# A change to a kernel

A Trainium2 kernel in raw Bass. Each change is traced through the code before it is run; then its result is given, and at the end why.

## The inputs

From the reference program:

~~~python
D_MODEL = 1024
BATCH = 1
SEQ = 512
DEPTH = 2
N_A_LAYERS = DEPTH // 2
N_B_LAYERS = DEPTH - N_A_LAYERS
CONV_WIDTH = 3
N_HEADS = 16
HEAD_DIM = D_MODEL // N_HEADS
N_KV_HEADS = 4
GQA_GROUP = N_HEADS // N_KV_HEADS
CMP_BLOCK = 32
CMP_STRIDE = 16
CMP_HIDDEN = 4 * HEAD_DIM
SEL_BLOCK = 64
SEL_TOP = 16
WINDOW = 512
Q_BLOCK = 128
N_EXPERTS = 16
N_GROUPS = 4
EXPERTS_PER_GROUP = N_EXPERTS // N_GROUPS
TOP_K = 2
D_FF_EXPERT = D_MODEL // 2
ALPHA = (2 * DEPTH) ** 0.25
BETA = (8 * DEPTH) ** -0.25
LN_EPS = 1e-5
NEG = -1e30
FORCE = 1e9
kernel_name = "hybrid_shortconv_nsa_yoco_moe"
_drawn_inputs = setup_inputs
def setup_inputs(seed: int = 0) -> dict:
    key = jax.random.key(seed)
    ks = jax.random.split(key, 24)
    f32 = jnp.float32
    D = D_MODEL
    nrm = lambda k, shape, s: jax.random.normal(k, shape, f32) * s
    gate_pattern = jnp.repeat(jnp.array([0.0, 0.0, 1.0, 0.0, 0.0, 1.0], f32), D)
    return {
        "x": nrm(ks[0], (BATCH, SEQ, D), 1.0),
        "c": nrm(ks[1], (BATCH, D), 1.0),
        "ada_w": nrm(ks[2], (DEPTH, D, 6 * D), 0.1 * D ** -0.5),
        "ada_b": gate_pattern[None, :] + nrm(ks[3], (DEPTH, 6 * D), 0.02),
        "ln_g": 1.0 + nrm(ks[4], (DEPTH, 2, D), 0.02),
        "ln_b": nrm(ks[5], (DEPTH, 2, D), 0.02),
        "conv_w_in": nrm(ks[6], (N_A_LAYERS, D, 3 * D), D ** -0.5),
        "conv_w": nrm(ks[7], (N_A_LAYERS, CONV_WIDTH, D), CONV_WIDTH ** -0.5),
        "conv_b": nrm(ks[8], (N_A_LAYERS, D), 0.02),
        "conv_w_out": nrm(ks[9], (N_A_LAYERS, D, D), BETA * D ** -0.5),
        "w_kv": nrm(ks[10], (D, 6 * N_KV_HEADS * HEAD_DIM), D ** -0.5),
        "cmp_pe": nrm(ks[11], (2, CMP_BLOCK, HEAD_DIM), 0.02),
        "cmp_w1": nrm(ks[12], (2, CMP_BLOCK * HEAD_DIM, CMP_HIDDEN), (CMP_BLOCK * HEAD_DIM) ** -0.5),
        "cmp_b1": nrm(ks[13], (2, CMP_HIDDEN), 0.02),
        "cmp_w2": nrm(ks[14], (2, CMP_HIDDEN, HEAD_DIM), CMP_HIDDEN ** -0.5),
        "cmp_b2": nrm(ks[15], (2, HEAD_DIM), 0.02),
        "w_qg": nrm(ks[16], (N_B_LAYERS, D, N_HEADS * HEAD_DIM + 3 * N_HEADS), D ** -0.5),
        "b_g": nrm(ks[17], (N_B_LAYERS, 3 * N_HEADS), 0.02),
        "w_o": nrm(ks[18], (N_B_LAYERS, N_HEADS * HEAD_DIM, D), BETA * (N_HEADS * HEAD_DIM) ** -0.5),
        "router_w": nrm(ks[19], (D, N_EXPERTS), D ** -0.5),
        "router_bias": nrm(ks[20], (N_EXPERTS,), 0.01),
        "w_gu": nrm(ks[21], (DEPTH, N_EXPERTS, D, 2 * D_FF_EXPERT), D ** -0.5),
        "w_down": nrm(ks[22], (DEPTH, N_EXPERTS, D_FF_EXPERT, D), BETA * D_FF_EXPERT ** -0.5),
    }
def setup_inputs(seed=0):
    import zlib
    import numpy as np
    out = dict(_drawn_inputs(seed))
    spreads = {}
    factors = {'cmp_pe': 13.681, 'cmp_b1': 5.288, 'cmp_b2': 4.704, 'b_g': 26.675}
    for name, (base, spread) in spreads.items():
        noise = np.random.default_rng([zlib.crc32(name.encode()), seed]).standard_normal(out[name].shape)
        drawn = base * np.exp(spread * noise) if base else spread * noise
        out[name] = __import__('jax').numpy.asarray(drawn.astype(out[name].dtype))
    for name, factor in factors.items():
        out[name] = (out[name] * factor).astype(out[name].dtype)
    return out
~~~

## The kernel

This version passes the check below. Parts that the changes do not touch are left out, as marked.

~~~python
from contextlib import ExitStack
import concourse.bass as bass
from concourse import mybir
F32 = mybir.dt.float32
F32R = mybir.dt.float32r
BF16 = mybir.dt.bfloat16
U32 = mybir.dt.uint32
ALU = mybir.AluOpType
ACT = mybir.ActivationFunctionType
AX_X = mybir.AxisListType.X
P = 128
BANK = 512
D = 1024
SEQ = 512
DEPTH = 2
KD = D // P
TT = SEQ // P
NH, HD, NKV = 16, 64, 4
GQA = NH // NKV
NCMP, CMP_STRIDE, CMP_BLOCK = 31, 16, 32
NE, NG, EPG, FF = 16, 4, 4, 512
# ... lines 22 to 24 left out
BLK = 2048
NRAW = 6
NSPLIT = 3
# ... lines 28 to 33 left out
def hybrid_trunk(nc, x, c, ada_w, ada_b, ln_g, ln_b, conv_w_in, conv_w, conv_b, conv_w_out,
# ... lines 35 to 49 left out
    B_KV = B_MOE[0] + NE * EBLK
    B_KVG = [B_KV, B_KV + 2, B_KV + 6]
# ... lines 52 to 58 left out
    with ExitStack() as ctx:
# ... lines 60 to 64 left out
        def at(name, shape, dt, offset):
            return nc.alloc_sbuf_tensor_at(name, shape, dt, offset=offset)
# ... lines 67 to 80 left out
            def at(self, value):
                return self.sem, self.base + value
        w_lo_at = place[0]
        raw = new("raw", [P, NRAW, BLK], F32)
        w_lo = at("w_lo", [P, NRAW, BLK], F32R, w_lo_at)
        w_hi_at = place[0]
        w_hi = new("w_hi", [P, NSPLIT, BLK], F32R)
        KB = 1024
# ... lines 89 to 94 left out
        ident = new("ident", [P, P], F32)
# ... lines 96 to 109 left out
        mod_cols = new("mod_cols", [P, 6, KD], F32)
# ... lines 111 to 113 left out
        xt = at("xt", [P, TT, D], F32, X0)
        z = at("z", [P, 4, SEQ + 2], F32, X0)
        ct = at("ct", [P, 4, SEQ], F32, X0 + 4 * (SEQ + 2) * 4)
        u_hi = at("u_hi", [P, KD, SEQ], F32R, U0)
        u_lo = at("u_lo", [P, KD, SEQ], F32R, U0 + 16 * KB)
        u_t = at("u_t", [P, KD, SEQ], F32, U0 + 16 * KB)
# ... lines 120 to 135 left out
        bank = [ctx.enter_context(nc.psum_tensor(f"bank{i}", [P, BANK], F32)) for i in range(8)]
        raw_in = [sem(f"raw_in{i}") for i in range(NRAW)]
        hi_done, lo_done, blk_used = sem("hi_done"), sem("lo_done"), sem("blk_used")
# ... lines 139 to 149 left out
        x_full = sem("x_full")
# ... lines 151 to 166 left out
        def row_free(eng, *keys):
            for key in keys:
                eng.sem_inc(row_used[row_slot(key)], 1)
# ... lines 170 to 183 left out
        def mm3(o, lh, ll, rh, rl, start, stop):
            nc.tensor.matmul(o, lh, rl, start=start, stop=False)
            nc.tensor.matmul(o, ll, rh, start=False, stop=False)
            return nc.tensor.matmul(o, lh, rh, start=False, stop=stop)
# ... lines 188 to 244 left out
        def pro_load(sp, n):
            h, v, part = n // 4, (SC1, SH1)[n // 2 % 2], n % 2
# ... lines 247 to 251 left out
        def pro_macs(dve, n):
            h, v, part = n // 4, n // 2 % 2, n % 2
            a = acc[:, v, h * BANK:(h + 1) * BANK]
            dve.wait_ge(*pro_in[n % 4].at(16 * (n // 4 + 1)))
            for kk in range(4):
# ... lines 257 to 259 left out
                else:
                    dve.wait_ge(*pro_mac.at(4 * n + kk))
# ... lines 262 to 292 left out
        def pro_copy_act(act):
            for k in range(4, KD):
                act.wait_ge(*pro_turned.at(k + 1))
                nc.scalar.activation(u_t[:, k, :], bank[4 + k % 4][:], ACT.Copy).then_inc(pro_act.sem, 1)
        def pro_parts_act(act, h):
            for k in range(4 * h, 4 * h + 4):
# ... lines 299 to 306 left out
                nc.scalar.activation(u_t[:, k, :], src, ACT.Copy, scale=acol[:, k:k + 1]).then_inc(pro_act.sem, 1)
# ... lines 308 to 321 left out
        def ada_loads(pool, s, j):
# ... lines 323 to 330 left out
            pool.dma_start((s.accs[0:1, n % s.n_acc, :] if s.bias is None else s.bias[0:1, :]), ada_b[l:l + 1, v * D:(v + 1) * D]).then_inc(s.bias_in.sem, 16)
# ... lines 332 to 377 left out
        def mod_sums(pe, s, j, banks):
# ... lines 379 to 382 left out
            for h in range(2):
                m = nc.tensor.matmul(banks[h][0:1, :], ones_col[:, 0:1],
                                     s.accs[:, n % s.n_acc, h * BANK:(h + 1) * BANK], start=True, stop=True)
            m.then_inc(s.summed.sem, 1)
        def mod_rows(act, s, j, banks):
# ... lines 388 to 391 left out
            dst = s.row[0:1, n % s.n_acc, :] if s.bias is None else s.row[0:1, :]
            for h in range(2):
                nc.scalar.activation(dst[:, h * BANK:(h + 1) * BANK], banks[h][0:1, :],
                                     ACT.Copy).then_inc(s.row_made.sem, 1)
        class Turn:
            def __init__(self, ready=None, banks=(4, 5, 6, 7), split=True):
                self.banks = banks
                self.ready = ready or Count("turn_ready", TT)
                self.turned = Count("turn_turned", 2 * TT)
                self.hi, self.lo = Count("turn_hi", 2 * TT), Count("turn_lo", 2 * TT * split)
        def turn_pe(pe, s, src, i):
            pe.wait_ge(*s.ready.at(i + 1))
            for h in range(2):
                n = 2 * i + h
                if n >= 4:
                    pe.wait_ge(*s.lo.at(n - 3))
                for q in range(4):
                    t = nc.tensor.transpose(bank[s.banks[n % 4]][:, q * P:(q + 1) * P],
                                            src[:, (4 * h + q) * P:(4 * h + q + 1) * P], ident[:])
                t.then_inc(s.turned.sem, 1)
        def turn_act(act, s, dst_hi, i):
            for h in range(2):
                n = 2 * i + h
                act.wait_ge(*s.turned.at(n + 1))
                nc.scalar.activation(dst_hi[:, 4 * h:4 * h + 4, i * P:(i + 1) * P],
                                     bank[s.banks[n % 4]][:].rearrange("p (k t) -> p k t", k=4),
                                     ACT.Copy).then_inc(s.hi.sem, 1)
        def turn_pe_plain(pe, s, src, i):
            pe.wait_ge(*s.ready.at(i + 1))
            for h in range(2):
                n = 2 * i + h
                if n >= 4:
                    pe.wait_ge(*s.hi.at(n - 3))
                for q in range(4):
# ... lines 426 to 459 stand in the diff
                n = 2 * i + h
                dve.wait_ge(*s.hi.at(n + 1))
                part = (slice(None), slice(4 * h, 4 * h + 4), slice(i * P, (i + 1) * P))
                nc.vector.tensor_tensor(dst_lo[part], bank[s.banks[n % 4]][:].rearrange("p (k t) -> p k t", k=4),
                                        dst_hi[part].bitcast(F32), ALU.subtract).then_inc(s.lo.sem, 1)
        def modulate(dve, s, l, sc, sh, i):
            if i == 0:
                wait_row(dve, ("mod", l, sc))
                wait_row(dve, ("mod", l, sh))
            if i >= 2:
                dve.wait_ge(*s.turned.at(2 * (i - 1)))
            u = us[:, i % 2, :]
            m = nc.vector.scalar_tensor_tensor(out=u, in0=row(("mod", l, sc)), scalar=1.0, in1=xt[:, i, :],
                                               op0=ALU.add, op1=ALU.mult)
            link(dve, dve_n, dve_step, m)
            m = nc.vector.tensor_tensor(u, u, row(("mod", l, sh)), ALU.add).then_inc(s.ready.sem, 1)
            if i == TT - 1:
                dve.wait_ge(*s.ready.at(TT))
                row_free(dve, ("mod", l, sc), ("mod", l, sh))
        class Norm:
            def __init__(self, l, w):
                self.l, self.w, self.gate = l, w, ("mod", l, (G1, G2)[w])
                (self.stat, self.root, self.coef, self.norm, self.gain, self.done) = (
                    Count("ln_" + n, TT) for n in ("stat", "root", "coef", "norm", "gain", "done"))
        def norm_stats(dve, s, i):
            for h in range(2):
                b = nc.vector.bn_stats(ln_stat[:, i, 6 * h:6 * h + 6], xt[:, i, h * BANK:(h + 1) * BANK])
                b.then_inc(dve_step, 1)
                dve_n[0] += 1
            dve.wait_ge(dve_step, dve_n[0])
            nc.vector.bn_aggr(ln_mv[:, i, 0:2], ln_stat[:, i, :].rearrange("p (a b) -> p a b", b=6)
                              ).then_inc(s.stat.sem, 1)
        def norm_root(act, s, i):
            act.wait_ge(*s.stat.at(i + 1))
            nc.scalar.activation(ln_mv[:, i, 2:3], ln_mv[:, i, 1:2], ACT.Sqrt, bias=eps_col[:, 0:1]
                                 ).then_inc(s.root.sem, 1)
        def norm_coef(dve, s, i):
            dve.wait_ge(*s.root.at(i + 1))
            link(dve, dve_n, dve_step, nc.vector.reciprocal(ln_mv[:, i, 3:4], ln_mv[:, i, 2:3]))
            nc.vector.tensor_scalar(ln_mv[:, i, 4:5], ln_mv[:, i, 0:1], ln_mv[:, i, 3:4], -1.0, ALU.mult,
                                    ALU.mult).then_inc(s.coef.sem, 1)
        def norm_apply(act, s, i):
            act.wait_ge(*s.coef.at(i + 1))
            nc.scalar.activation(xt[:, i, :], xt[:, i, :], ACT.Identity, bias=ln_mv[:, i, 4:5],
                                 scale=ln_mv[:, i, 3:4]).then_inc(s.norm.sem, 1)
        def norm_rows_pool(pool, s, turn):
            wait_row(pool, ("g", s.l, s.w))
            wait_row(pool, ("b", s.l, s.w))
            pool.wait_ge(*turn.lo.at(2 * TT))
            for i in range(TT):
                nc.gpsimd.tensor_tensor(xt[:, i, :], xt[:, i, :], row(("g", s.l, s.w)), ALU.mult).then_inc(s.gain.sem, 1)
                pool.wait_ge(*s.gain.at(i + 1))
                nc.gpsimd.tensor_tensor(xt[:, i, :], xt[:, i, :], row(("b", s.l, s.w)), ALU.add).then_inc(s.done.sem, 1)
# ... lines 513 to 517 left out
        def norm_last_dve(dve, s, i):
            if i == 0:
                wait_row(dve, ("g", s.l, s.w))
                wait_row(dve, ("b", s.l, s.w))
            dve.wait_ge(*s.stat.at(i + 1))
            nc.vector.scalar_tensor_tensor(out=xt[:, i, :], in0=xt[:, i, :], scalar=ln_mv[:, i, 0:1],
                                           in1=row(("g", s.l, s.w)), op0=ALU.subtract, op1=ALU.mult).then_inc(s.gain.sem, 1)
            dve.wait_ge(*s.root.at(i + 1))
            nc.vector.reciprocal(ln_mv[:, i, 3:4], ln_mv[:, i, 2:3]).then_inc(s.coef.sem, 1)
            dve.wait_ge(*s.gain.at(i + 1))
            dve.wait_ge(*s.coef.at(i + 1))
            nc.vector.scalar_tensor_tensor(out=xt[:, i, :], in0=xt[:, i, :], scalar=ln_mv[:, i, 3:4],
                                           in1=row(("b", s.l, s.w)), op0=ALU.mult, op1=ALU.add).then_inc(s.done.sem, 1)
        norms = {(l, w): Norm(l, w) for l in range(DEPTH) for w in range(2)}
        turn_u, turn_moe0, turn_x, turn_q, turn_moe1 = (
# ... lines 533 to 538 left out
        def proj_pe(pe, s, b0, free, between):
            for n in range(2):
                for kh in range(2):
                    b = b0 + 2 * n + kh
                    pe.wait_ge(lo_done, b + 1)
                    if kh == 0:
                        free(n)
                    wh = w_hi[:, b % NSPLIT, :].rearrange("p (k n) -> p k n", k=4)
                    wl = w_lo[:, b % NRAW, :].rearrange("p (k n) -> p k n", k=4)
                    if n == 1 and kh == 0:
                        cols_pe(pe, moes[0])
                    for i in range(TT):
                        if n == 0 and kh == 1 and i == 0:
                            pe.wait_ge(conv_lo, 2 * 4)
                        if n == 1 and kh == 0 and i == TT - 1:
                            pe.wait_ge(*moes[0].pre.at(1))
# ... lines 555 to 559 left out
                        if kh == 1 and i < TT - 1:
                            m.then_inc(s.mm.sem, 1)
                        if n == 0 and kh == 1 and i == 1:
                            between()
                    m.then_inc(blk_used, 1)
        def proj_residual(dve, s, ln, n, i):
            if n == 0 and i == 0:
                wait_row(dve, ln.gate)
            if i < TT - 1:
                dve.wait_ge(*s.mm.at((TT - 1) * n + i + 1))
            else:
                dve.wait_ge(blk_used, s.b0 + 2 * n + 2)
# ... lines 572 to 578 left out
        conv_c, conv_z, conv_t, conv_v, conv_hi, conv_lo = (sem("conv_" + n) for n in ("c", "z", "t", "v", "hi", "lo"))
# ... lines 580 to 585 left out
        def conv_product(eng, g, m):
            if m < 3:
                eng.wait_ge(conv_mm, 3 * g + m + 1)
            else:
                eng.wait_ge(blk_used, conv_order.index((g, 1)) + 1)
        def conv_pe(pe):
            for b in range(N_CIN):
# ... lines 593 to 597 left out
                pe.wait_ge(lo_done, b + 1)
                wh = w_hi[:, b % NSPLIT, :].rearrange("p (k n) -> p k n", k=4)
                wl = w_lo[:, b % NRAW, :].rearrange("p (k n) -> p k n", k=4)
                for m in range(4):
# ... lines 602 to 608 left out
                    for kk in range(4):
# ... lines 610 to 612 left out
                        c_ = slice(m * P, (m + 1) * P)
                        mm = mm3(conv_bank(g, m)[:], wh[:, kk, c_], wl[:, kk, c_], u_hi[:, k, :], u_lo[:, k, :],
                                 start=(k == 0), stop=(k == KD - 1))
                    if kh == 1 and m < 3:
                        mm.then_inc(conv_mm, 1)
# ... lines 618 to 622 left out
                mm.then_inc(blk_used, 1)
# ... lines 624 to 631 left out
        def conv_act(act):
            for b in range(N_CIN):
                g, kh = conv_order[b]
                half, part = g // 3, g % 3
# ... lines 636 to 638 left out
                if kh == 1:
                    if part == 0:
                        for m in range(4):
# ... lines 642 to 646 left out
                            nc.scalar.activation(ct[:, m, :], conv_bank(g, m)[:], ACT.Copy).then_inc(conv_c, 1)
                    if part == 1:
                        for m in range(4):
                            q = 4 * half + m
                            act.wait_ge(conv_z, q + 1)
                            nc.scalar.activation(ct[:, m, :], z[:, m, 2:2 + SEQ], ACT.Identity,
                                                 bias=small[:, C_CB + q:C_CB + q + 1],
                                                 scale=small[:, C_CW + 16 + q:C_CW + 17 + q]).then_inc(conv_t, 1)
                    if part == 2:
                        for m in range(4):
                            q = 4 * half + m
                            act.wait_ge(conv_v, q + 1)
                            nc.scalar.activation(v_hi[:, q, :], ct[:, m, :], ACT.Copy).then_inc(conv_hi, 1)
# ... lines 660 to 669 left out
        def conv_dve(dve):
            for b in range(N_CIN):
                g, kh = conv_order[b]
                half, part = g // 3, g % 3
# ... lines 674 to 716 left out
        def front_dve(dve, s, proj, b0, times):
            l, ln = s.l, s.ln0
# ... lines 719 to 791 left out
        PAIRS = NE // 2
# ... lines 793 to 861 left out
        moes = [Moe(l) for l in range(DEPTH)]
# ... lines 863 to 1043 left out
        def step_hi(act, s, pair, p, i):
            b, slot, used, hslot = step_block(s, pair, p, i)
            if not isinstance(b, int) or b < B_END:
                act.wait_ge(raw_in[slot], 16 * used + 16)
                act.wait_ge(blk_used, b - NSPLIT + 1)
                nc.scalar.activation(w_hi[:, hslot, :], raw[:, slot, :], ACT.Copy).then_inc(hi_done, 1)
        def step_lo(dve, s, pair, p, i):
            b, slot, _, hslot = step_block(s, pair, p, i)
            if not isinstance(b, int) or b < B_END:
                dve.wait_ge(hi_done, b + 1)
                nc.vector.tensor_tensor(w_lo[:, slot, :], raw[:, slot, :], w_hi[:, hslot, :].bitcast(F32),
                                        ALU.subtract).then_inc(lo_done, 1)
        def gate_up(pe, s, pair, p, i, q, j):
            b, slot, _, hslot = step_block(s, pair, p, i)
            pe.wait_ge(lo_done, b + 1)
            for kk in range(2):
                k = 2 * j + kk
                for h in range(2):
                    c_ = slice(kk * D + h * FF, kk * D + (h + 1) * FF)
# ... lines 1063 to 1065 left out
        def expert_pe(pe, s, pair, p, last=False):
# ... lines 1067 to 1090 left out
            for j in range(2):
                b, slot, _, hslot = step_block(s, pair, p, j + (2 if last else 4))
                pe.wait_ge(lo_done, b + 1)
                for kk in range(2):
                    k = 2 * j + kk
                    for h in range(2):
                        c_ = slice(kk * D + h * BANK, kk * D + (h + 1) * BANK)
# ... lines 1098 to 1100 left out
        def expert_act(act, s, pair, p, last=False):
# ... lines 1102 to 1122 left out
            act.wait_ge(blk_used, s.b0 + EBLK * (e + 1) + (0 if last else 2))
# ... lines 1124 to 1130 left out
        def expert_dve(dve, s, pair, p, last=False):
# ... lines 1132 to 1136 left out
            else:
                dve.wait_ge(blk_used, s.b0 + EBLK * (NE - 1))
# ... lines 1139 to 1181 left out
        class Over:
            def __init__(self, l):
                (self.weights_in, self.gate_up, self.silu, self.h, self.turned, self.ht, self.down,
                 self.added, self.step) = (
                    sem(f"over{l}_" + n) for n in ("weights_in", "gate_up", "silu", "h", "turned", "ht",
# ... lines 1187 to 1195 left out
        def over_sp(sp, s):
            o = overs[s.l]
            with if_over(sp, s):
                sp.wait_ge(blk_used, s.b0 + EBLK * NE)
# ... lines 1200 to 1205 left out
        def over_pe(pe, s):
            o = overs[s.l]
            with if_over(pe, s):
                pe.wait_ge(*s.y_made.at(NE))
                with pe.Fori(0, NE) as e:
                    pe.wait_ge(o.weights_in, 32 * e + 32)
                    for i in range(TT):
# ... lines 1213 to 1223 left out
                        m.then_inc(o.turned, 1)
# ... lines 1225 to 1232 left out
        def over_act(act, s):
            o = overs[s.l]
            with if_over(act, s):
                with act.Fori(0, NE) as e:
                    for i in range(TT):
                        act.wait_ge(o.gate_up, TT * e + i + 1)
                        nc.scalar.activation(over_sg[:], bank[0][:], ACT.Silu).then_inc(o.silu, 1)
                        act.wait_ge(o.turned, TT * e + i + 1)
# ... lines 1241 to 1243 left out
        def over_dve(dve, s):
# ... lines 1245 to 1248 left out
            with if_over(dve, s):
                dve.wait_ge(blk_used, s.b0 + EBLK * NE)
# ... lines 1251 to 1270 left out
                wait_row(dve, s.ln.gate)
# ... lines 1272 to 1276 left out
        def moe_sp(sp, s, next_blocks):
# ... lines 1278 to 1288 left out
            with sp.Fori(1, PAIRS - 1) as pair:
                step_load(sp, s, pair, 0)
                step_load(sp, s, pair, 1)
            step_load(sp, s, PAIRS - 1, 0)
            step_load(sp, s, PAIRS - 1, 1, last=True)
# ... lines 1294 to 1296 left out
        def moe_pool(pool, s):
            for p in range(2):
                pool.wait_ge(*s.u_out[p].at(32))
            for e in range(NE):
                gather(pool, s, e // 2, e % 2)
                if e == 2:
                    row_load(pool, ("mod", s.l, G2))
                    pool.wait_ge(*s.ln0.done.at(TT))
                    row_free(pool, ("g", s.l, 0), ("b", s.l, 0))
                    row_load(pool, ("g", s.l, 1))
                    row_load(pool, ("b", s.l, 1))
            for p in range(2):
                pool.wait_ge(*s.y_out[p].at(16 * (PAIRS - p)))
# ... lines 1310 to 1314 left out
                                            in_offset=bass.IndirectOffsetOnAxis(ap=yrow[:, k, i:i + 1], axis=0)
                                            ).then_inc(s.yg_in[i].sem, 16)
            if s.l == 0:
                norm_rows_pool(pool, s.ln, turn_x)
        def moe_act(act, s):
            act.wait_ge(*s.exp_in.at(1))
            nc.scalar.activation(aff[:], aff[:], ACT.Exp).then_inc(s.expd.sem, 1)
            rows_act(act, s, 0, 0)
            begin_act(act, s)
# ... lines 1324 to 1335 stand in the diff
            dve.wait_ge(*s.listed.at(1))
            one_hot(dve, s, 0, 0)
            one_hot(dve, s, 0, 1)
            list_dve(dve, s, 0, 0)
            list_dve(dve, s, 0, 1)
            x_rows_dve(dve, s, 0)
            x_rows_dve(dve, s, 1)
            rows_dve(dve, s, 0, 0)
            x_rows_dve(dve, s, 2)
            x_rows_dve(dve, s, 3)
            places_dve(dve, s)
            begin_dve(dve, s)
            all_experts(dve, expert_dve, s)
# ... lines 1349 to 1370 stand in the diff
            y = us[:, i % 2, :]
            for h in range(2):
                c_ = slice(h * BANK, (h + 1) * BANK)
                m = nc.vector.tensor_tensor(y[:, c_], bank[2 * (i % 2) + h][:], row(s.ln.gate)[:, c_], ALU.mult)
            m.then_inc(s.gated.sem, 1)
            dve.wait_ge(*s.gated.at(i + 1))
            nc.vector.scalar_tensor_tensor(out=xt[:, i, :], in0=xt[:, i, :], scalar=ALPHA, in1=y, op0=ALU.mult,
                                           op1=ALU.add).then_inc(s.res.sem, 1)
            dve.wait_ge(*s.res.at(i + 1))
        def combine_pe(pe, s, i):
# ... lines 1381 to 1383 left out
            if i >= 2:
                pe.wait_ge(*s.gated.at(i - 1))
            for h in range(2):
                c_ = slice(h * BANK, (h + 1) * BANK)
                o = bank[2 * (i % 2) + h][:]
                nc.tensor.matmul(o, dg[:, 2 * i, :], yg[2 * i][:, c_], start=True, stop=False)
                nc.tensor.matmul(o, dg[:, 2 * i + 1, :], yg[2 * i + 1][:, c_], start=False, stop=False)
            if i == 0:
                pe.wait_ge(*s.y_made.at(NE))
            for h in range(2):
                c_ = slice(h * BANK, (h + 1) * BANK)
                m = nc.tensor.matmul(bank[2 * (i % 2) + h][:], woh_t[:, i, :], ye[:, 1, c_], start=False, stop=True)
            m.then_inc(s.comb.sem, 1)
        def moe_pe(pe, s, proj):
            front_pe(pe, s, proj)
            places_pe(pe, s)
            list_pe(pe, s, 0, 0)
            list_pe(pe, s, 0, 1)
            pe.wait_ge(*s.turn.hi.at(2 * TT))
            pe.wait_ge(*s.tok_made.at(2))
            rows_pe(pe, s, 0, 0)
            begin_pe(pe, s)
            all_experts(pe, expert_pe, s)
# ... lines 1407 to 1416 stand in the diff
        VW = HD
        vsw = at("vsw", [P, 2, TT, NKV, VW], F32, S0)
        S1 = S0 + (2 * TT * NKV * VW * 4 + 31) // 32 * 32
        kct = at("kct", [P, 4, SEQ], F32, S1)
        fl = at("fl", [P, 16, NC4], F32, S1 + 8 * KB)
        fl_lo = at("fl_lo", [P, 16, NC4], F32R, S1 + 8 * KB)
        fl_hi = at("fl_hi", [P, 16, NC4], F32R, S1 + 16 * KB)
        q2 = at("q2", [P, 2, GQA, SEQ], F32R, S1)
        vo0 = at("vo0", [P, 2, SEQ], F32R, S1 + 16 * KB)
        prob = at("prob", [P, 3, SEQ], F32, S1 + 20 * KB)
        prob_t = at("prob_t", [P, 3, SEQ], F32, S1 + 26 * KB)
        k2 = at("k2", [P, NKV, 4, SEQ], F32R, V0)
        vo = at("vo", [P, NKV, 4, SEQ], F32R, V0)
# ... lines 1430 to 1434 left out
        gate_t = at("gate_t", [P, SEQ], F32, S1 + 14 * KB)
# ... lines 1436 to 1459 left out
        prob_ct = at("prob_ct", [P, SEQ], F32, A0 + 10 * KB)
        vb2 = at("vb2", [P, HD], F32, S1 + 3 * KB + 512)
        kv_mm, kv_copy, kv_khi, kv_klo, kv_v = (sem("kv_" + n) for n in ("mm", "copy", "khi", "klo", "v"))
        fl_made, fl_hi_made, fl_lo_made = sem("fl_made"), sem("fl_hi"), sem("fl_lo")
        att_in, att_const = sem("att_in"), sem("att_const")
        gelu_made, kc_mm, kcf_made, kc_hi_made, kc_made = (sem(n) for n in ("gelu_made", "kc_mm", "kcf_made",
                                                                            "kc_hi_made", "kc_made"))
        wg_in, wg_hi_made, wg_lo_made, gate_mm, gate_sum, gate_sig, gate_made = (
            sem(n) for n in ("wg_in", "wg_hi_made", "wg_lo_made", "gate_mm", "gate_sum", "gate_sig", "gate_made"))
# ... lines 1469 to 1499 stand in the diff
                pe.wait_ge(kv_v, 4)
            for kh in range(2):
                b = B_KVG[g] + kh
# ... lines 1503 to 1534 stand in the diff
                if m < 3:
                    act.wait_ge(kv_mm, m + 1)
                else:
                    act.wait_ge(blk_used, B_KVG[0] + 2)
                nc.scalar.activation(kct[:, m, :], bank[m][:], ACT.Copy).then_inc(kv_copy, 1)
        def k_hi_act(act, g):
            for m in range(2):
                act.wait_ge(kv_mm, 3 + 5 * (g - 1) + m + 1)
                src = bank[kbanks[g][m]]
                for h in range(2):
                    part = slice(h * HD, (h + 1) * HD)
                    for o in range(2):
                        a = nc.scalar.activation(k2[o * HD:(o + 1) * HD, 2 * m + h, g - 1, :],
                                                 src[part, :], ACT.Copy)
                    a.then_inc(kv_khi, 1)
        def k_lo_dve(dve, g):
            for m in range(2):
                src = bank[kbanks[g][m]]
                for h in range(2):
                    dve.wait_ge(kv_khi, 4 * (g - 1) + 2 * m + h + 1)
                    part = slice(h * HD, (h + 1) * HD)
                    for o in range(2):
                        a = nc.vector.tensor_tensor(k2[o * HD:(o + 1) * HD, 2 * m + h, 2 + g - 1, :],
                                                    src[part, :], k2[part, 2 * m + h, g - 1, :].bitcast(F32),
                                                    ALU.subtract)
                    a.then_inc(kv_klo, 1)
        def v_dve(dve, g):
            for i in range(TT):
                if i < TT - 1:
                    dve.wait_ge(kv_mm, 3 + 5 * (g - 1) + 2 + i + 1)
                else:
                    dve.wait_ge(blk_used, B_KVG[g] + 2)
                nc.vector.tensor_copy(vsw[:, g - 1, i, :, :],
                                      bank[vbanks[g][i]][:, 0:2 * P].rearrange("p (h d) -> p h d", d=HD)
                                      ).then_inc(kv_v, 1)
        def flat_dve(dve, i):
            dve.wait_ge(kv_copy, 2 * i + 2)
            if i:
                dve.wait_ge(fl_hi_made, 1)
                dve.wait_ge(blk_used, B_CMP[0] + 2)
# ... lines 1575 to 1586 left out
        def flat_act(act, i):
            act.wait_ge(fl_made, i + 1)
            if i:
                act.wait_ge(blk_used, B_CMP[0] + 2)
            nc.scalar.activation(fl_hi[:], fl[:], ACT.Copy).then_inc(fl_hi_made, 1)
# ... lines 1592 to 1596 left out
        def compress_pe(pe, i, kh):
            if kh == 0:
                pe.wait_ge(fl_lo_made, i + 1)
                if i == 0:
                    pe.wait_ge(kv_copy, 4)
# ... lines 1602 to 1604 left out
            pe.wait_ge(lo_done, b + 1)
            wh = w_hi[:, b % NSPLIT, :].rearrange("p (k n) -> p k n", n=HC * P)
            wl = w_lo[:, b % NRAW, :].rearrange("p (k n) -> p k n", n=HC * P)
            for kk in range(8):
                k = 8 * kh + kk
                for hc in range(HC):
                    c_ = slice(hc * P, (hc + 1) * P)
                    mm = mm3(cmp_bank(i, hc)[:, 0:NC4], wh[:, kk, c_], wl[:, kk, c_], fl_hi[:, k, :],
                             fl_lo[:, k, :], start=(k == 0), stop=(k == 15))
            mm.then_inc(blk_used, 1)
        def compress_out_pe(pe, i):
            if i == 0:
                pe.wait_ge(att_in, 16 * 3)
                pe.wait_ge(*turn_q.lo.at(2 * TT))
            pe.wait_ge(gelu_made, 2 * (i + 1))
            if i == 0:
                for hc in range(HC):
                    mm = nc.tensor.matmul(bank[2][0:HD, 0:NC4], w2[:, 0, hc, :], h1[:, 0, hc, :],
                                          start=(hc == 0), stop=(hc == HC - 1))
            else:
                for h in range(NKV):
                    for hc in range(HC):
                        mm = nc.tensor.matmul(bank[3][0:NCMP, h * HD:(h + 1) * HD],
                                              h1[:, 1, hc, h * NCMP:(h + 1) * NCMP], w2[:, 1, hc, :],
                                              start=(hc == 0), stop=(hc == HC - 1))
            mm.then_inc(kc_mm, 1)
        def gelu_act(act, i):
            act.wait_ge(blk_used, B_CMP[i] + 2)
            for hc in range(HC):
                nc.scalar.activation(h1[:, i, hc, :], cmp_bank(i, hc)[:, 0:NC4], ACT.Gelu_apprx_tanh,
                                     bias=small[:, C_B1 + 2 * i + hc:C_B1 + 2 * i + hc + 1]).then_inc(gelu_made, 1)
# ... lines 1636 to 1656 left out
        SCALE = HD ** -0.5
        def gate_pe(pe):
            pe.wait_ge(*turn_q.lo.at(2 * TT))
# ... lines 1660 to 1664 left out
        def q_pe(pe):
            pe.wait_ge(kv_klo, 8)
# ... lines 1667 to 1678 left out
        def q_part_pe(pe, g, c_, k):
            b = B_Q + g
            if k == 0:
                pe.wait_ge(lo_done, b + 1)
                if g == 1 and c_ == 0:
                    pe.wait_ge(gate_sum, 1)
                elif g:
                    pe.wait_ge(q_lo, 4 * g + 2 * c_)
# ... lines 1687 to 1689 left out
            if k == KD - 1:
                m.then_inc(blk_used if c_ else q_mm, 1)
        def q_heads_act(act, g, c_):
            if c_ == 0:
                act.wait_ge(q_mm, g + 1)
            else:
                act.wait_ge(blk_used, B_Q + g + 1)
            for h in range(2):
                part = slice(h * HD, (h + 1) * HD)
                nc.scalar.activation(q2[part, g % 2, 2 * c_ + h, :], q_bank(g, c_)[part, :], ACT.Copy,
                                     scale=SCALE).then_inc(q_hi, 1)
        def q_heads_dve(dve, g, c_):
            for h in range(2):
                dve.wait_ge(q_hi, 4 * g + 2 * c_ + h + 1)
                part, other = slice(h * HD, (h + 1) * HD), slice((1 - h) * HD, (2 - h) * HD)
# ... lines 1705 to 1707 left out
        def wg_act(act):
            act.wait_ge(wg_in, 16)
            nc.scalar.activation(wg_hi[:], wg[:], ACT.Copy).then_inc(wg_hi_made, 1)
# ... lines 1711 to 1713 left out
        def q_act(act):
            act.wait_ge(gate_mm, 1)
            nc.scalar.activation(gate_t[0:3 * NH, :], bank[6][0:3 * NH, :], ACT.Copy).then_inc(gate_copied, 1)
# ... lines 1717 to 1722 left out
        def q_dve(dve):
# ... lines 1724 to 1729 left out
            dve.wait_ge(*turn_q.turned.at(2 * TT))
# ... lines 1731 to 1755 left out
        def scores_pe(pe, u):
# ... lines 1757 to 1760 left out
            if is_cmp(u):
# ... lines 1762 to 1764 left out
                for i in range(TT):
                    for h in range(GQA):
# ... lines 1767 to 1769 left out
                        m = nc.tensor.matmul(o_, q, kc2_lo[:, g, :], start=False, stop=(i == TT - 1 and h == GQA - 1),
                                             skip_group_check=True)
# ... lines 1772 to 1788 left out
        def values_pe(pe, us_):
# ... lines 1790 to 1793 left out
            if kind == 0:
                if pair >= 2:
                    pe.wait_ge(att_olo, pair - 1)
                for x in range(2):
                    nc.tensor.matmul(o[x * HD:(x + 1) * HD, :], vcz[:, g, hh_ + x, :], prob_ct[:], start=True, stop=False,
                                     skip_group_check=True)
# ... lines 1800 to 1808 left out
        def o_hi_act(act, pair):
            act.wait_ge(att_v, 5 * pair + 5)
            nc.scalar.activation(v_chunk(pair, 0), bank[5 + pair % 2][:], ACT.Copy).then_inc(att_oh, 1)
# ... lines 1812 to 1839 left out
        def out_tile_pe(pe, n, kh, i):
            b = B_O + 2 * n + kh
            if i == 0:
                pe.wait_ge(lo_done, b + 1)
# ... lines 1844 to 1850 left out
            if n == 1 and kh == 0 and i == TT - 1:
                pe.wait_ge(*moes[1].pre.at(1))
            o = bank[wo.banks[4 * n + i]]
            wh = w_hi[:, b % NSPLIT, :].rearrange("p (k n) -> p k n", k=4)
            wl = w_lo[:, b % NRAW, :].rearrange("p (k n) -> p k n", k=4)
# ... lines 1856 to 1862 left out
            if i == TT - 1:
                m.then_inc(blk_used, 1)
            elif kh == 1:
                m.then_inc(wo.mm.sem, 1)
# ... lines 1867 to 1899 left out
        def exp_act(act, u):
# ... lines 1901 to 1908 left out
            for q, (br, i, c0) in enumerate(PIECES[kind]):
                w = (i + 1) * P
                m = nc.scalar.activation(prob[:, n % 3, c0:c0 + w], bank[u % 3][:, c0:c0 + w], ACT.Exp,
                                         bias=snm[:, u % 4, q:q + 1], accum_out=asum[:, u % 4, q:q + 1])
            m.then_inc(att_exp, 1)
        def probs_act(act, u):
# ... lines 1915 to 1924 left out
            nc.scalar.activation(dst, bank[3 + u % 2][:], ACT.Copy).then_inc(att_tc, 1)
# ... lines 1926 to 1992 left out
        def scale_pool(pool, u):
# ... lines 1994 to 1997 left out
            else:
                for q, (br, i, c0) in enumerate(PIECES[kind]):
                    part = prob[:, n % 3, c0:c0 + (i + 1) * P]
                    gate = gates[:, i, GQA * g + hh_, 1 + br:2 + br]
                    m = nc.gpsimd.tensor_scalar(part, part, rsum[:, u % 4, q:q + 1], gate, ALU.mult, ALU.mult)
            m.then_inc(att_sc, 1)
        def attention_pool(pool):
            pool.wait_ge(*turn_q.ready.at(TT))
            nc.gpsimd.memset(vcz[:], 0.0).then_inc(vcz_made, 1)
            pool.wait_ge(vcz_made, 1)
            pool.wait_ge(kc_made, 3)
            for r in range(GQA):
                nc.gpsimd.tensor_copy(vcz[32 * r:32 * r + NCMP, :, r, :], vc[0:NCMP, :, :]).then_inc(vcz_made, 1)
# ... lines 2011 to 2017 stand in the diff
            kv_pe(pe, 2)
            pe.wait_ge(gelu_made, 2)
            turn_pe(pe, turn_q, us[:, 0, :], 0)
            pe.wait_ge(kv_v, 8)
            turn_pe(pe, turn_q, us[:, 1, :], 1)
            compress_pe(pe, 1, 0)
            turn_pe(pe, turn_q, us[:, 0, :], 2)
            turn_pe(pe, turn_q, us[:, 1, :], 3)
# ... lines 2026 to 2031 left out
        def att_act(act):
            split_hi(act, B_KVG[0] + NSPLIT)
            kct_act(act)
            split_hi(act, B_KVG[0] + 1 + NSPLIT)
            flat_act(act, 0)
            split_hi(act, B_KVG[1] + NSPLIT)
            k_hi_act(act, 1)
            split_hi(act, B_KVG[1] + 1 + NSPLIT)
# ... lines 2040 to 2043 left out
            split_hi(act, B_KVG[2] + NSPLIT)
            wg_act(act)
            k_hi_act(act, 2)
            split_hi(act, B_KVG[2] + 1 + NSPLIT)
            turn_act(act, turn_q, u_hi, 0)
            turn_act(act, turn_q, u_hi, 1)
            split_hi(act, B_CMP[1] + NSPLIT)
            turn_act(act, turn_q, u_hi, 2)
            turn_act(act, turn_q, u_hi, 3)
# ... lines 2053 to 2057 left out
            front_act(act, moes[1], B_O)
# ... lines 2059 to 2116 left out
        def att_sp(sp):
# ... lines 2118 to 2120 left out
            for i in range(TT):
                sp.wait_ge(*norms[0, 1].done.at(i + 1))
                sp.dma_start(scratch["x"][i * P:(i + 1) * P, :], xt[:, i, :]).then_inc(x_saved, 16)
# ... lines 2124 to 2129 left out
            sp.wait_ge(blk_used, B_Q)
# ... lines 2131 to 2136 left out
            for i in range(TT):
                sp.dma_start(xt[:, i, :], scratch["x"][i * P:(i + 1) * P, :]).then_inc(x_back, 16)
        block = ctx.enter_context(nc.Block())
        @block.sync
        def _(sp):
# ... lines 2142 to 2144 left out
            sp.dma_start(xt[:, :, 0:BANK], x_tiles[:, :, 0:BANK]).then_inc(x_in, 16)
# ... lines 2146 to 2148 left out
            sp.dma_start(xt[:, :, BANK:D], x_tiles[:, :, BANK:D]).then_inc(x_in2.sem, 16)
# ... lines 2150 to 2160 left out
            for i in range(TT):
                sp.dma_start(xt[:, i, :], x[0, i * P:(i + 1) * P, :]).then_inc(x_back, 16)
# ... lines 2163 to 2165 left out
            for i in range(TT):
                sp.wait_ge(*norms[1, 1].done.at(i + 1))
                sp.dma_start(out[0, i * P:(i + 1) * P, :], xt[:, i, :]).then_inc(stored, 16)
            sp.wait_ge(stored, 16 * (TT + DEPTH))
        @block.gpsimd
        def _(pool):
# ... lines 2172 to 2177 left out
            pool.wait_ge(blk_used, N_CIN)
# ... lines 2179 to 2271 left out
~~~

## The check

Each version is built for the chip and then run in the instruction-level simulator with its race detector on. The run must end, and the outputs must be finite and agree with the reference within bounds. A version can fail by a data race, a semaphore race, a deadlock, NaN or inf, wrong values, a read of memory that it has not written, or a refusal by the build. The simulator fills memory that was never written with NaN and refuses most reads of bytes that still belong to an earlier tile.

## Change 1, to the kernel above

~~~diff
--- before.py
+++ after.py
@@ -426,34 +426,35 @@
                     t = nc.tensor.transpose(bank[s.banks[n % 4]][:, q * P:(q + 1) * P],
                                             src[:, (4 * h + q) * P:(4 * h + q + 1) * P], ident[:])
                 t.then_inc(s.turned.sem, 1)
-        def turn_pe_cols(pe, s, i):
-            pe.wait_ge(*s.ready.at(i + 1))
-            for h in range(2):
-                n = 2 * i + h
-                if n >= 4:
-                    pe.wait_ge(x_full, n - 3)
-                for q in range(4):
-                    t = nc.tensor.transpose(bank[s.banks[n % 4]][:, q * P:(q + 1) * P],
-                                            xt[:, i, (4 * h + q) * P:(4 * h + q + 1) * P], ident[:])
+        def turn_pair_pe(pe, s, half):
+            pe.wait_ge(*s.ready.at(2 * half + 2))
+            for c in range(4):
+                if half:
+                    pe.wait_ge(x_full, c + 1)
+                for k in (2 * c, 2 * c + 1):
+                    for ti in range(2):
+                        col0 = k % 2 * 2 * P + ti * P
+                        t = nc.tensor.transpose(bank[s.banks[c]][:, col0:col0 + P],
+                                                xt[:, 2 * half + ti, k * P:(k + 1) * P], ident[:])
                 t.then_inc(s.turned.sem, 1)
-        def turn_act_cols(act, s, g, b, i):
-            t = slice(i * P, (i + 1) * P)
-            for h in range(2):
-                n = 2 * i + h
-                act.wait_ge(*s.turned.at(n + 1))
-                for q in range(4):
-                    k = 4 * h + q
-                    m = nc.scalar.activation(u_t[:, k, t], bank[s.banks[n % 4]][:, q * P:(q + 1) * P], ACT.Identity,
-                                             bias=b[:, k:k + 1], scale=g[:, k:k + 1])
+        def turn_pair_act(act, s, g, b, half):
+            t = slice(half * 2 * P, (half + 1) * 2 * P)
+            for c in range(4):
+                act.wait_ge(*s.turned.at(4 * half + c + 1))
+                for k in (2 * c, 2 * c + 1):
+                    m = nc.scalar.activation(u_t[:, k, t], bank[s.banks[c]][:, k % 2 * 2 * P:(k % 2 + 1) * 2 * P],
+                                             ACT.Identity, bias=b[:, k:k + 1], scale=g[:, k:k + 1])
                 m.then_inc(x_full, 1)
-            for h in range(2):
-                act.wait_ge(x_full, 2 * i + h + 1)
-                nc.scalar.activation(u_hi[:, 4 * h:4 * h + 4, t], u_t[:, 4 * h:4 * h + 4, t], ACT.Copy).then_inc(s.hi.sem, 1)
-        def turn_dve_cols(dve, s, i):
-            t = slice(i * P, (i + 1) * P)
-            for h in range(2):
-                part = (slice(None), slice(4 * h, 4 * h + 4), t)
-                dve.wait_ge(*s.hi.at(2 * i + h + 1))
+        def hi_pair_act(act, s, half):
+            t = slice(half * 2 * P, (half + 1) * 2 * P)
+            for c in range(4):
+                act.wait_ge(x_full, 4 * half + c + 1)
+                nc.scalar.activation(u_hi[:, 2 * c:2 * c + 2, t], u_t[:, 2 * c:2 * c + 2, t], ACT.Copy).then_inc(s.hi.sem, 1)
+        def lo_pair_dve(dve, s, half):
+            t = slice(half * 2 * P, (half + 1) * 2 * P)
+            for c in range(4):
+                part = (slice(None), slice(2 * c, 2 * c + 2), t)
+                dve.wait_ge(*s.hi.at(4 * half + c + 1))
                 nc.vector.tensor_tensor(u_lo[part], u_t[part], u_hi[part].bitcast(F32), ALU.subtract).then_inc(s.lo.sem, 1)
         def turn_dve(dve, s, dst_hi, dst_lo, i):
             for h in range(2):
@@ -1324,12 +1325,27 @@
             all_experts(act, expert_act, s)
             over_act(act, s)
             step_hi(act, s, PAIRS - 1, 1, 4)
+            if s.l == 0:
+                tail_act(act, s)
+                return
             for i in range(TT):
                 norm_root(act, s.ln, i)
-                if s.l == 0:
-                    norm_apply(act, s.ln, i)
-                    turn_act_cols(act, turn_x, mod_cols[:, 4, :], mod_cols[:, 5, :], i)
             step_hi(act, s, PAIRS - 1, 1, 5)
+            step_hi(act, s, PAIRS - 1, 1, 6)
+        def tail_act(act, s):
+            g, b = mod_cols[:, 4, :], mod_cols[:, 5, :]
+            step_hi(act, s, PAIRS - 1, 1, 5)
+            for i in range(2):
+                norm_root(act, s.ln, i)
+                norm_apply(act, s.ln, i)
+            turn_pair_act(act, turn_x, g, b, 0)
+            norm_root(act, s.ln, 2)
+            norm_apply(act, s.ln, 2)
+            hi_pair_act(act, turn_x, 0)
+            norm_root(act, s.ln, 3)
+            norm_apply(act, s.ln, 3)
+            turn_pair_act(act, turn_x, g, b, 1)
+            hi_pair_act(act, turn_x, 1)
             step_hi(act, s, PAIRS - 1, 1, 6)
         def moe_dve(dve, s):
             route_dve(dve, s)
@@ -1349,22 +1365,29 @@
             over_dve(dve, s)
             step_lo(dve, s, PAIRS - 1, 1, 4)
             wait_row(dve, s.ln.gate)
+            if s.l == 0:
+                tail_dve(dve, s)
+                return
             for i in range(TT):
-                if i >= 1 and s.l == 0:
-                    norm_coef(dve, s.ln, i - 1)
                 end_residual(dve, s, i)
                 norm_stats(dve, s.ln, i)
                 if i == TT - 1:
                     row_free(dve, s.ln.gate)
-                if s.l == 1:
-                    norm_last_dve(dve, s.ln, i)
-                elif i >= 2:
-                    turn_dve_cols(dve, turn_x, i - 2)
-            if s.l == 0:
-                norm_coef(dve, s.ln, TT - 1)
-                turn_dve_cols(dve, turn_x, TT - 2)
-                turn_dve_cols(dve, turn_x, TT - 1)
+                norm_last_dve(dve, s.ln, i)
             step_lo(dve, s, PAIRS - 1, 1, 5)
+            step_lo(dve, s, PAIRS - 1, 1, 6)
+        def tail_dve(dve, s):
+            for i in range(TT):
+                end_residual(dve, s, i)
+                norm_stats(dve, s.ln, i)
+                if i == 2:
+                    lo_pair_dve(dve, turn_x, 0)
+                if i == TT - 1:
+                    row_free(dve, s.ln.gate)
+                norm_coef(dve, s.ln, i)
+                if i == 1:
+                    step_lo(dve, s, PAIRS - 1, 1, 5)
+            lo_pair_dve(dve, turn_x, 1)
             step_lo(dve, s, PAIRS - 1, 1, 6)
         def end_residual(dve, s, i):
             dve.wait_ge(*s.comb.at(i + 1))
@@ -1407,10 +1430,12 @@
             over_pe(pe, s)
             for i in range(TT):
                 combine_pe(pe, s, i)
-                if s.l == 0 and i >= 1:
-                    turn_pe_cols(pe, turn_x, i - 1)
+                if s.l == 0 and i == 2:
+                    turn_pair_pe(pe, turn_x, 0)
             if s.l == 0:
-                turn_pe_cols(pe, turn_x, TT - 1)
+                kv_first_pe(pe, 0, 0)
+                turn_pair_pe(pe, turn_x, 1)
+                kv_first_pe(pe, 1, 0)
         SEL, WIN = 0, 1
         HC = 2
         NC4 = NKV * NCMP
@@ -1469,31 +1494,31 @@
         gate_copied, gate_turned = sem("gate_copied"), sem("gate_turned")
         q_mm, q_hi, q_lo = sem("q_mm"), sem("q_hi"), sem("q_lo")
         x_saved = sem("x_saved")
-        def kv_first_pe(pe, kh, wh, wl):
-            if kh == 0:
-                pe.wait_ge(*moes[0].gated.at(TT))
-                for m in range(4):
+        def kv_first_pe(pe, kh, half):
+            b = B_KVG[0] + kh
+            pe.wait_ge(lo_done, b + 1)
+            wh = w_hi[:, b % NSPLIT, :].rearrange("p (k n) -> p k n", k=4)
+            wl = w_lo[:, b % NRAW, :].rearrange("p (k n) -> p k n", k=4)
+            t = slice(half * 2 * P, (half + 1) * 2 * P)
+            pe.wait_ge(*turn_x.lo.at(TT * half + 2 * kh + 2))
+            for m in range(4):
+                if kh == 0 and half == 0:
+                    pe.wait_ge(*moes[0].gated.at(3 + m // 2))
                     nc.tensor.matmul(bank[m][:], identb[:], before_b[:, 0:1].to_broadcast([P, SEQ]), start=True, stop=False,
                                      skip_group_check=True)
-            for half in range(2) if kh == 0 else (None,):
-                if half is None:
-                    t = slice(0, SEQ)
-                else:
-                    pe.wait_ge(*turn_x.lo.at(TT * (half + 1)))
-                    t = slice(half * 2 * P, (half + 1) * 2 * P)
-                for m in range(4):
-                    c_ = slice(m * P, (m + 1) * P)
-                    for kk in range(4):
-                        k = 4 * kh + kk
-                        nc.tensor.matmul(bank[m][:, t], wh[:, kk, c_], u_lo[:, k, t], start=False, stop=False,
-                                         skip_group_check=True)
-                        nc.tensor.matmul(bank[m][:, t], wl[:, kk, c_], u_hi[:, k, t], start=False, stop=False,
-                                         skip_group_check=True)
-                        mm = nc.tensor.matmul(bank[m][:, t], wh[:, kk, c_], u_hi[:, k, t], start=False,
-                                              stop=(k == KD - 1), skip_group_check=True)
-                    if kh == 1 and m < 3:
-                        mm.then_inc(kv_mm, 1)
-            mm.then_inc(blk_used, 1)
+                c_ = slice(m * P, (m + 1) * P)
+                for kk in range(4):
+                    k = 4 * kh + kk
+                    nc.tensor.matmul(bank[m][:, t], wh[:, kk, c_], u_lo[:, k, t], start=False, stop=False,
+                                     skip_group_check=True)
+                    nc.tensor.matmul(bank[m][:, t], wl[:, kk, c_], u_hi[:, k, t], start=False, stop=False,
+                                     skip_group_check=True)
+                    mm = nc.tensor.matmul(bank[m][:, t], wh[:, kk, c_], u_hi[:, k, t], start=False,
+                                          stop=(k == KD - 1), skip_group_check=True)
+                if kh == 1 and half == 1 and m < 3:
+                    mm.then_inc(kv_mm, 1)
+            if half == 1:
+                mm.then_inc(blk_used, 1)
         kbanks, vbanks = {1: (4, 5), 2: (0, 1)}, {1: (6, 7, 0, 1), 2: (4, 5, 6, 7)}
         def kv_pe(pe, g):
             if g == 2:
@@ -1503,32 +1528,28 @@
                 pe.wait_ge(lo_done, b + 1)
                 wh = w_hi[:, b % NSPLIT, :].rearrange("p (k n) -> p k n", k=4)
                 wl = w_lo[:, b % NRAW, :].rearrange("p (k n) -> p k n", k=4)
-                if g == 0:
-                    kv_first_pe(pe, kh, wh, wl)
-                    continue
-                for m in range(4 if g == 0 else 2):
+                for m in range(2):
                     for kk in range(4):
                         k = 4 * kh + kk
                         c_ = slice(m * P, (m + 1) * P)
-                        o = bank[m if g == 0 else kbanks[g][m]][:]
+                        o = bank[kbanks[g][m]][:]
                         mm = mm3(o, wh[:, kk, c_], wl[:, kk, c_], u_hi[:, k, :], u_lo[:, k, :],
                                  start=(k == 0), stop=(k == KD - 1))
-                    if kh == 1 and not (g == 0 and m == 3):
+                    if kh == 1:
                         mm.then_inc(kv_mm, 1)
-                if g:
-                    for i in range(TT):
-                        if kh == 0 and g == 1 and i == 2:
-                            pe.wait_ge(kv_copy, 2)
-                        if kh == 0 and g == 2 and i == 0:
-                            pe.wait_ge(kv_klo, 4)
-                        for kk in range(4):
-                            k = 4 * kh + kk
-                            t = slice(i * P, (i + 1) * P)
-                            mm = mm3(bank[vbanks[g][i]][:, 0:2 * P], u_hi[:, k, t], u_lo[:, k, t],
-                                     wh[:, kk, 2 * P:4 * P], wl[:, kk, 2 * P:4 * P], start=(k == 0),
-                                     stop=(k == KD - 1))
-                        if kh == 1 and i < TT - 1:
-                            mm.then_inc(kv_mm, 1)
+                for i in range(TT):
+                    if kh == 0 and g == 1 and i == 2:
+                        pe.wait_ge(kv_copy, 2)
+                    if kh == 0 and g == 2 and i == 0:
+                        pe.wait_ge(kv_klo, 4)
+                    for kk in range(4):
+                        k = 4 * kh + kk
+                        t = slice(i * P, (i + 1) * P)
+                        mm = mm3(bank[vbanks[g][i]][:, 0:2 * P], u_hi[:, k, t], u_lo[:, k, t],
+                                 wh[:, kk, 2 * P:4 * P], wl[:, kk, 2 * P:4 * P], start=(k == 0),
+                                 stop=(k == KD - 1))
+                    if kh == 1 and i < TT - 1:
+                        mm.then_inc(kv_mm, 1)
                 mm.then_inc(blk_used, 1)
         def kct_act(act):
             for m in range(4):
@@ -2011,7 +2032,8 @@
             for u in range(NU):
                 scale_pool(pool, u)
         def att_pe(pe):
-            kv_pe(pe, 0)
+            kv_first_pe(pe, 0, 1)
+            kv_first_pe(pe, 1, 1)
             kv_pe(pe, 1)
             compress_pe(pe, 0, 0)
             compress_pe(pe, 0, 1)
~~~

### Trace

1. The hunks, in order.
 - Turn helpers: `turn_pe_cols`, `turn_act_cols`, `turn_dve_cols` become `turn_pair_pe`, `turn_pair_act`, `hi_pair_act`, `lo_pair_dve`. They touch `s.banks`, `xt`, `u_t`, `u_hi`, `u_lo`, and the semaphores `ready`, `turned`, `x_full`, `hi`, `lo`.
 - `moe_act`: layer 0 leaves through `tail_act`; layer 1 keeps its roots and `step_hi` 5 and 6.
 - `moe_dve`: layer 0 leaves through `tail_dve`; layer 1 keeps `norm_last_dve`.
 - `moe_pe`: `turn_pair_pe` 0 after `combine_pe` 2, then `kv_first_pe(0,0)`, `turn_pair_pe` 1, `kv_first_pe(1,0)`.
 - `kv_first_pe`: split by `(kh, half)`, with its own weight views, banks 0 to 3, `gated`, `kv_mm`, `blk_used`.
 - `kv_pe`: the g = 0 branches go.
 - `att_pe`: calls `kv_first_pe(0,1)` and `(1,1)`.

2. Turn layout. For c = 0, k = 0 and 1: `col0 = k % 2 * 2 * P + ti * P` gives 0, 128, 256, 384. ACT reads `k % 2 * 2 * P:(k % 2 + 1) * 2 * P`, so 0:256 for k = 0 and 256:512 for k = 1, into `u_t[:, k, t]` of width 256. For c = 3, k = 6 and 7 behave the same. In half 1, tiles 2 and 3 land at columns 256:512. Shapes and indices agree.

3. Do the counts still fit? `turned`, `hi`, `lo` and `x_full` each get one increment per c, 4 per half, 8 in all, as before (2 for each of 4 tiles). `norm_rows_pool` waits `turn.lo.at(2 * TT)` = 8, which remains the total.

4. Bank reuse in half 1. PE waits `x_full, c + 1` before rewriting `s.banks[c]`. ACT raises `x_full` to c + 1 on the second of its two reads of that bank, and ScalarE is a strict FIFO. That closes the reuse. The banks of `turn_x` stand in left-out lines; the default is (4, 5, 6, 7), disjoint from `combine_pe`'s 0 to 3.

5. `u_t` and `u_lo` share bytes at `U0 + 16 * KB`. `lo_pair_dve` overwrites `u_t[part]` in place after `hi.at(4 * half + c + 1)`, and that increment comes from the ACT read of the same part. The last reader is done by then.

6. Banks 0 to 3 in `kv_first_pe(0,0)`. m = 0, 1 wait `gated.at(3)`: tile 2 used banks 0 and 1, and DVE has read them. m = 2, 3 wait `gated.at(4)`: tile 3 used banks 2 and 3. The matmul with `start=True` covers all 512 columns, so later `start=False` pieces in either half accumulate on set bits. The early `stop` for half 0 at k = 7 precedes more half 1 matmuls in the same bank; the Trainium skill, in "PSUM — Partial Sum Buffer", says `last_mm` has no observable effect, and the calls carry `skip_group_check=True`.

7. Weight blocks. `att_act` begins at `B_KVG[0] + NSPLIT`, so steps 4, 5, 6 appear to be blocks B_KV, +1, +2. `step_hi` for +1 waits `blk_used` B_KV − 1, and for +2 waits B_KV, both reached when the experts end. `blk_used` now rises only in half 1, once per block; `w_hi` slots for +3 and later wait for that. `step_block` itself is left out.

8. Now the wait order across ACT, DVE and PE in the layer 0 tail, run by hand. Tile 0: DVE does `end_residual` and `norm_stats` (stat 1), ACT `norm_root` (root 1), DVE `norm_coef(0)` (coef 1), ACT `norm_apply(0)`. Tile 1 repeats this: stat 2, root 2, coef 2, second apply. DVE then does `step_lo` 5; ACT did `step_hi` 5 first, so it has its source.

9. Tile 2 on PE: `combine_pe` 2 needs `gated.at(1)`, which is met. `turn_pair_pe(0)` waits `ready.at(2)`; the source of `ready` is in the left-out definition of `turn_x`, presumably the norm count, now 2. `turned` climbs to 4. ACT's `turn_pair_act(..., 0)` brings `x_full` to 4.

10. Tile 2 on DVE: `end_residual(2)`, `norm_stats(2)` gives stat 3. Next in program order, under `if i == 2:`, stands `lo_pair_dve(dve, turn_x, 0)`, whose first act at c = 0 is `dve.wait_ge(*s.hi.at(4 * half + c + 1))`, i.e. `hi.at(1)`. `norm_coef(dve, s.ln, i)` for i = 2 is written after it.

11. Who raises `turn_x.hi` to 1? Only `hi_pair_act(act, turn_x, 0)`. In `tail_act` it follows `norm_root(act, s.ln, 2)` and `norm_apply(act, s.ln, 2)`. The root passes with stat 3 and gives root 3. The apply opens with `act.wait_ge(*s.coef.at(i + 1))`, i.e. `coef.at(3)`.

12. Can `coef` already be 3? Its increments are in `norm_coef` (and `norm_last_dve`, which layer 0 does not run). DVE has run `norm_coef` for 0 and 1 only, so it is 2. The third increment is behind the DVE's wait on `hi.at(1)`. ACT waits for DVE's coef 3, DVE waits for ACT's hi 1: a closed cycle.

13. Could anything else open it? The removed `turn_act_cols`, whose ACT copy raised `hi` right after each tile's turn, is gone. The old DVE loop ran `norm_coef(i - 1)` before `end_residual(i)` and took the low part two tiles behind, so no such cycle lay there. Pool waits at `turn.lo.at(2 * TT)` and raises neither semaphore. PE raises neither: it goes on to `combine_pe` 3 and then halts in `kv_first_pe(0,0)` on `turn_x.lo.at(2)` or, for m ≥ 2, `gated.at(4)`. Waits in an engine's stream are met in program order, so no schedule lets `norm_coef(2)` pass the DVE wait.

14. Remaining places: layer 1 keeps root, stats and `norm_last_dve` in a workable order. `att_pe`'s two half 1 calls raise `kv_mm` to 3 and `blk_used` by 2, which match `kct_act`. Whether the earlier `step_hi` 5 overwrites bytes aliased with `yg` cannot be read from the printed lines.

15. Weighing: the layout, counts and banks hold. The cycle between `norm_apply(2)` before `hi_pair_act(0)` on ACT and `lo_pair_dve(0)` before `norm_coef(2)` on DVE is met on every schedule, in layer 0, before any output is stored. The forecast is a run that stops in deadlock.

Verdict before the run: it deadlocks (chance of passing: 3 in 100).

### Result

The version deadlocked.

~~~text
DeadlockException: Deadlock detected!
simulate(): machine quiescent with 37 timeline(s) still parked — deadlock:
  core 0 I-1071: parked on SemWait { wait: SyncWait { sync_type: semaphore, id: 139, ant_name: Some("turn_lo"), wait_mode: sem_ge_imm, wait_value: Some(16), wait_reg: None }, receive_overhead_ns: 35 }
  core 0 I-2103: parked on SemWait { wait: SyncWait { sync_type: semaphore, id: 150, ant_name: Some("ln_coef"), wait_mode: sem_ge_imm, wait_value: Some(7), wait_reg: None }, receive_overhead_ns: 8 }
[cut]
~~~

## Trying a fix

Steps 10 to 12 found this cycle. The message's `ln_coef` 7 is likely base 4 plus `coef.at(3)`; `turn_lo` 16 is likely Pool's `turn.lo.at(2 * TT)`. The list is cut. The repair must raise coef 3 before DVE waits for `hi`.

~~~diff
--- before.py
+++ after.py
@@ -1381,9 +1381,9 @@
                 end_residual(dve, s, i)
                 norm_stats(dve, s.ln, i)
-                if i == 2:
-                    lo_pair_dve(dve, turn_x, 0)
                 if i == TT - 1:
                     row_free(dve, s.ln.gate)
                 norm_coef(dve, s.ln, i)
+                if i == 2:
+                    lo_pair_dve(dve, turn_x, 0)
                 if i == 1:
                     step_lo(dve, s, PAIRS - 1, 1, 5)
~~~

`norm_coef` 2 needs only root 3, which ACT raises before it waits for coef 3. ACT then reaches `hi_pair_act` 0, DVE takes the low parts, and tile 3 follows with the same order on both engines. No count or byte range changes. The remaining risk is a second fault behind the first: memory shared with the earlier `step_hi` 5, or the split accumulation in banks 0 to 3. The printed waits cover the visible uses, so a pass is likely. Chance of passing: 87 in 100.

The patched version passed the check.

The run confirms the reordered DVE stream in the simulator; the patched version was not run on a chip. The patch cures the fault: it adds no wait and keeps the paired turn and both early `kv_first_pe` calls. Another place to mend is `tail_act`, with `hi_pair_act(act, turn_x, 0)` ahead of `norm_apply(act, s.ln, 2)`; it was not run. The sentence that the repair must raise coef 3 before DVE waits for `hi` is therefore too strict: that order would raise `hi` without coef 3. The readings of the message's numbers rest on the left-out part of `Count`, and no run tested the hunks alone.

## Why change 1 failed

An engine meets its waits in program order, so an increment placed behind a wait cannot help to satisfy it. Before the change, `moe_dve` ran `norm_coef(i - 1)` ahead of the low part of tile i - 2, so that part waited for nothing behind itself. A chip would hang too (not run): the Trainium skill's "Debugging Trainium Hangs" names unsatisfiable semaphore waits as a cause.

The trace in hindsight. The forecast before the run was right, and steps 10 to 12 decided it. Step 13 is false in "or, for m ≥ 2, `gated.at(4)`": `kv_first_pe(0,0)` waits for `turn_x.lo.at(2)` before its m loop, and `lo` never rises in the failing version, so PE reaches no `gated` wait there. The cycle is untouched by this. Step 9's "presumably the norm count", step 4's default banks and step 7's block numbers rested on left-out lines. The patched version keeps the early `step_hi` 5, so its pass answers the doubt in step 14 in the simulator; for the chip it settles nothing.

To carry over. When a change reorders work on engines that feed each other by semaphores, write their streams side by side for each tile, and check that no wait stands before an increment that the other engines need, directly or through one another, in order to satisfy it.
